# A change to a kernel

A Trainium2 kernel in raw Bass. Each change is traced through the code before it is run; then its result is given, and at the end why.

## The inputs

From the reference program:

~~~python
D_MODEL = 1024
BATCH = 1
SEQ = 1024
DEPTH = 1
DEC_BATCH = 8
DEC_SEQ = 4
PAST_LEN = 4096
PAGE_SIZE = 128
M_HEADS = 4
M_HEAD_DIM = D_MODEL // M_HEADS
M_WIDTH = M_HEADS * M_HEAD_DIM
M_CHUNK = 128
A_HEADS = 16
A_KV_HEADS = 4
A_GROUP = A_HEADS // A_KV_HEADS
A_HEAD_DIM = D_MODEL // A_HEADS
A_Q_WIDTH = A_HEADS * A_HEAD_DIM
A_KV_WIDTH = A_KV_HEADS * A_HEAD_DIM
WINDOW = 128
ROPE_DIM = A_HEAD_DIM // 4
ROPE_THETA = 500000.0
N_GROUPS = 4
EXPERTS_PER_GROUP = 8
N_EXPERTS = N_GROUPS * EXPERTS_PER_GROUP
TOP_K = 2
EXPERT_FF = D_MODEL // 4
MOE_BLOCK = 128
EPS = 1e-6
SPLITS = (M_WIDTH, M_WIDTH, M_WIDTH, M_WIDTH, 2 * M_HEADS, A_Q_WIDTH, A_KV_WIDTH, A_KV_WIDTH, D_MODEL, D_MODEL)
IN_WIDTH = sum(SPLITS)
kernel_name = 'hybrid_mlstm_swa_hmoe_step'
_drawn_inputs = setup_inputs
def setup_inputs(seed: int = 0) -> dict:
    key = jax.random.key(seed)
    ks = jax.random.split(key, 32)
    f32 = jnp.float32
    nrm = lambda k, shape, scale: jax.random.normal(k, shape, f32) * scale
    cache_rows = min(WINDOW, PAST_LEN)
    b_if = jnp.concatenate([
        nrm(ks[8], (DEPTH, M_HEADS), 0.1),
        jnp.broadcast_to(jnp.linspace(3.0, 6.0, M_HEADS, dtype=f32), (DEPTH, M_HEADS)) + nrm(ks[9], (DEPTH, M_HEADS), 0.1),
    ], axis=-1)
    return {
        'x_prompt': nrm(ks[0], (BATCH, SEQ, D_MODEL), 1.0),
        'x_sample': nrm(ks[1], (DEC_BATCH, DEC_SEQ, D_MODEL), 1.0),
        'state_C': nrm(ks[2], (DEPTH, DEC_BATCH, M_HEADS, M_HEAD_DIM, M_HEAD_DIM), 0.05),
        'state_n': nrm(ks[3], (DEPTH, DEC_BATCH, M_HEADS, M_HEAD_DIM), 0.05),
        'state_m': nrm(ks[4], (DEPTH, DEC_BATCH, M_HEADS), 1.0),
        'cache_k': nrm(ks[5], (DEPTH, DEC_BATCH, cache_rows, A_KV_HEADS, A_HEAD_DIM), 1.0),
        'cache_v': nrm(ks[6], (DEPTH, DEC_BATCH, cache_rows, A_KV_HEADS, A_HEAD_DIM), 1.0),
        'w_in': nrm(ks[7], (DEPTH, D_MODEL, IN_WIDTH), D_MODEL ** -0.5),
        'b_if': b_if,
        'norm_mix': 1.0 + nrm(ks[10], (DEPTH, D_MODEL), 0.05),
        'mlstm_norm': 1.0 + nrm(ks[11], (DEPTH, M_WIDTH), 0.05),
        'attn_sinks': nrm(ks[12], (DEPTH, A_HEADS), 0.5),
        'w_proj_a': nrm(ks[13], (DEPTH, M_WIDTH, D_MODEL), M_WIDTH ** -0.5),
        'w_proj_b': nrm(ks[14], (DEPTH, A_Q_WIDTH, D_MODEL), A_Q_WIDTH ** -0.5),
        'w_out': nrm(ks[15], (DEPTH, D_MODEL, D_MODEL), D_MODEL ** -0.5),
        'norm_ffn': 1.0 + nrm(ks[16], (DEPTH, D_MODEL), 0.05),
        'w_group': nrm(ks[17], (DEPTH, D_MODEL, N_GROUPS), D_MODEL ** -0.5),
        'b_group': nrm(ks[18], (DEPTH, N_GROUPS), 0.01),
        'w_router': nrm(ks[19], (DEPTH, D_MODEL, N_EXPERTS), D_MODEL ** -0.5),
        'b_router': nrm(ks[20], (DEPTH, N_EXPERTS), 0.01),
        'w_gate_e': nrm(ks[21], (DEPTH, N_EXPERTS, D_MODEL, EXPERT_FF), D_MODEL ** -0.5),
        'w_up_e': nrm(ks[22], (DEPTH, N_EXPERTS, D_MODEL, EXPERT_FF), D_MODEL ** -0.5),
        'w_down_e': nrm(ks[23], (DEPTH, N_EXPERTS, EXPERT_FF, D_MODEL), EXPERT_FF ** -0.5),
        'norm_final': 1.0 + nrm(ks[24], (D_MODEL,), 0.05),
    }
def setup_inputs(seed=0):
    import zlib
    import numpy as np
    out = dict(_drawn_inputs(seed))
    spreads = {}
    factors = {'attn_sinks': 7.528, 'b_group': 3.593, 'b_router': 3.135}
    for name, (base, spread) in spreads.items():
        noise = np.random.default_rng([zlib.crc32(name.encode()), seed]).standard_normal(out[name].shape)
        drawn = base * np.exp(spread * noise) if base else spread * noise
        out[name] = jnp.asarray(drawn.astype(out[name].dtype))
    for name, factor in factors.items():
        out[name] = (out[name] * factor).astype(out[name].dtype)
    return out
~~~

## The kernel

This version passes the check below. Parts that the changes do not touch are left out, as marked.

~~~python
from contextlib import ExitStack
import numpy as np
import concourse.bass as bass
from concourse import mybir
F32 = mybir.dt.float32
F32R = mybir.dt.float32r
BF16 = mybir.dt.bfloat16
I32 = mybir.dt.int32
U32 = mybir.dt.uint32
ALU = mybir.AluOpType
ACT = mybir.ActivationFunctionType
AX = mybir.AxisListType
D = 1024
KT = D // 128
TP = 1024
NPT = TP // 128
NB, DS = 8, 4
TS = NB * DS
T = TP + TS
NT = NPT + 1
NC = 352
NG = T // NC
MH, MD = 4, 256
AH, AG, AD = 16, 4, 64
WIN = 128
NX = 4
NGRP, EPG, NE, FF = 4, 8, 32, 256
CW = 256
CHUNK = KT * CW
NOVER = (2 * T) // 128
NBLK = NE + NOVER
# ... lines 32 to 47 left out
def rows(t):
    return 128 if t < NPT else TS
def build(nc, x_prompt, x_sample, state_C, state_n, state_m, cache_k, cache_v, w_in, b_if, norm_mix,
# ... lines 51 to 59 left out
    x2_d = nc.dram_tensor("x2_scratch", (T, D), F32, kind="Internal").ap()
# ... lines 61 to 63 left out
    yp = y_prompt[0]
    ys_out = y_sample.rearrange("b t d -> (b t) d")
# ... lines 66 to 73 left out
    with ctx:
        def sem(name):
            return ctx.enter_context(nc.semaphore(name))
        def alloc(stack, name, shape, dt=F32):
            return stack.enter_context(nc.sbuf_tensor(name, shape, dt))
# ... lines 79 to 90 left out
        def C(name, p=128):
            o, w = OFF[name]
            return cst[0:p, o:o + w]
        s1 = ExitStack()
        with s1:
# ... lines 96 to 139 left out
            with sc_:
                nd = alloc(sc_, "nd", [128, NT, MD + 1])
# ... lines 142 to 182 left out
        with s3:
            a3 = lambda n, s, dt=F32: alloc(s3, n, s, dt)
# ... lines 185 to 190 stand in the diff
                mixT = b3("mixT", [128, KT, T])
                sgt = [b3(f"sgt{i}", [128, T]) for i in range(2)]
                tmp3 = b3("tmp3", [128, NC])
        s4 = ExitStack()
        with s4:
            a4 = lambda n, s, dt=F32: alloc(s4, n, s, dt)
            idx = a4("idx", [128, 2, NBLK], I32)
            slot = a4("slot", [128, 2, NT], I32)
            wgt = a4("wgt", [128, 2, NT])
            ovt = a4("ovt", [1, 2, NOVER], I32)
            s4a = ExitStack()
            with s4a:
                b4 = lambda n, s, dt=F32: alloc(s4a, n, s, dt)
                x2 = b4("x2", [128, NT, D])
                s4n = ExitStack()
                with s4n:
                    gF = alloc(s4n, "gF", [128, D])
                    h2 = [alloc(s4n, f"h2{i}", [128, D]) for i in range(2)]
                OR = b4("OR", [128, 2 * NT, 128])
                b4("rest", [128, 3 * D - 2 * NT * 128])
                h2T = b4("h2T", [128, KT, 128])
                wr = b4("wr", [128, KT, 128])
                rb = b4("rb", [128, 36])
                LG = b4("LG", [128, NT, 8])
                LE = b4("LE", [128, NT, NE])
                m8 = b4("m8", [128, NT, 8])
                i8 = b4("i8", [128, NT, 8], U32)
                v8 = b4("v8", [128, NT, 8])
                j8 = b4("j8", [128, NT, 8], U32)
# ... lines 220 to 225 stand in the diff
                R = b4("R", [128, NT + 1, NE])
                RO = b4("RO", [128, 2, NT, NE])
                onesf = b4("onesf", [128, 128])
                cnt = b4("cnt", [128, 4, NE])
                thr = b4("thr", [128, 8])
                cmp8 = b4("cmp8", [128, NE, 8])
                cmpq = b4("cmpq", [128, 2 * NT, 8])
                ge = b4("ge", [128, NT, NGRP])
                sl = b4("sl", [128, 8, 2 * NT])
                ovf = b4("ovf", [1, 2, NOVER])
                cmp = b4("cmp", [1, NOVER, NE])
                OB = b4("OB", [128, 2 * NT, 2, NBLK])
                big = b4("big", [128, 1])
                emp = b4("emp", [128, 2, NBLK])
            s4b = ExitStack()
            with s4b:
                c4 = lambda n, s, dt=F32: alloc(s4b, n, s, dt)
                stg = stage + [c4(f"stg{i}", [128, CHUNK]) for i in range(4)]
                xg = [c4(f"xg{i}", [128, D]) for i in range(2)]
                xh = [c4(f"xh{i}", [128, KT, 128], F32R) for i in range(2)]
                xl = [c4(f"xl{i}", [128, KT, 128], F32R) for i in range(2)]
                ixs = [c4(f"ixs{i}", [128, 1], I32) for i in range(2)]
                dxs = [c4(f"dxs{i}", [128, 1], I32) for i in range(2)]
                sg_ = c4("sg_", [128, FF])
                hh = c4("hh", [128, FF])
# ... lines 251 to 263 stand in the diff
        WL = [w[:, :] for w in wlo] + [fl[:, i * CHUNK:(i + 1) * CHUNK] for i in range(4)]
        pb = [ctx.enter_context(nc.psum_tensor(f"pb{i}", [128, 512], F32)) for i in range(4)]
        pw = ctx.enter_context(nc.psum_tensor("pw", [128, 2, 512], F32))
        pq = ctx.enter_context(nc.psum_tensor("pq", [128, 2, 512], F32))
# ... lines 268 to 275 left out
        ld_x = [sem(f"ld_x{i}") for i in range(NX)]
# ... lines 277 to 346 left out
        ld_n = sem("ld_n")
# ... lines 348 to 350 left out
        f_tr = sem("f_tr")
# ... lines 352 to 354 left out
        q_sg = sem("q_sg")
        q_mm = sem("q_mm")
        q_ev = sem("q_ev")
        mx_hi = sem("mx_hi")
        mx_lo = sem("mx_lo")
        ld_x2 = sem("ld_xs")
# ... lines 361 to 367 left out
        st_h = [sem(f"st_h{i}") for i in range(2)]
        n_tr = sem("n_tr")
        n_tc = sem("n_tc")
        n_lg = sem("n_lg")
        n_lc = sem("n_lc")
        init_r = sem("init_r")
        r_v = sem("r_v")
# ... lines 375 to 382 stand in the diff
        e_xh = sem("e_xh")
        e_xl = sem("e_xl")
# ... lines 385 to 395 left out
        f_o = sem("f_o")
        st_f = [sem(f"st_f{i}") for i in range(NX)]
# ... lines 398 to 418 left out
        def tok(t):
            return slice(t * 128, t * 128 + rows(t))
# ... lines 421 to 440 left out
        def _(sp):
# ... lines 442 to 448 left out
            for t in range(NT):
                if t >= NX:
                    sp.wait_ge(x_n, t - NX + 1)
                sp.dma_start(xt[t % NX][0:rows(t), :], xrows(t)).then_inc(ld_x[t % NX], 16)
                if t == 0:
                    sp.dma_start(gB[:, :], norm_mix.to_broadcast([128, D])).then_inc(ld_c, 16)
# ... lines 455 to 491 left out
            def qkv(dst, src, sem_):
# ... lines 493 to 496 left out
                sp.dma_start(dst[:, ZK:ZO], src[:, ZK:ZO]).then_inc(sem_, 16)
            for i in range(4):
                for b in range(2):
                    sp.wait_ge(X_tr, BL(i, b - 2))
                    qkv(X[b], zt_d[tok(2 * i + b), :], ld_X[b])
                    if i == 1 and b == 0:
# ... lines 503 to 507 left out
                        for cache, dst in ((cache_k, kc), (cache_v, vc)):
                            sp.dma_start(dst[:, :, :], cache[0].rearrange("b w g d -> w b (g d)")).then_inc(ld_b, 16)
# ... lines 510 to 524 left out
            sp.dma_start(tng[:, :], mlstm_norm.to_broadcast([128, D])).then_inc(ld_n, 16)
            for n in range(2 * NT):
# ... lines 527 to 529 left out
                if n >= NX:
                    sp.wait_ge(f_tr, n - NX + 1)
                sp.dma_start(tin[n % NX][0:rows(t), :], (hm_d, o_d)[p][tok(t), :]).then_inc(ld_t[n % NX], 16)
# ... lines 533 to 535 left out
                if t == NT - 1:
                    for k in range(KT):
                        r = KT * p + k
                        if r >= 2:
                            sp.wait_ge(q_ev, 3 * (r - 1))
                        sp.dma_start(sgt[r % 2][:, :], zg_d[r * 128:(r + 1) * 128, :]).then_inc(ld_q[r % 2], 16)
# ... lines 542 to 550 stand in the diff
                sp.dma_start(wr[:, :, 0:NGRP], w_group[0].rearrange("(k p) n -> p k n", p=128)).then_inc(ld_r, 16)
                sp.dma_start(wr[:, :, NGRP:NGRP + NE], w_router[0].rearrange("(k p) n -> p k n", p=128)).then_inc(ld_r, 16)
# ... lines 553 to 558 left out
            for t in range(NT):
                sp.wait_ge(o_ev, 3 * NT + t + 1)
                sp.dma_start(x2_d[tok(t), :], x2[0:rows(t), t, :]).then_inc(st_x, 16)
            def expert_weights(e, par, n, back, ms=range(3)):
                for m in ms:
# ... lines 564 to 567 left out
                    sp.dma_start(stg[s][:, :].rearrange("p (k n) -> p k n", k=KT if m < 2 else 2), src
                                 ).then_inc(ld_w[s], 16)
            sp.wait_ge(r_v, R_END)
            sp.wait_ge(st_x, 16 * NT)
            for i in range(2):
# ... lines 573 to 582 stand in the diff
                    used_ = sp.value_load(ovt[0:1, 0, bass.ds(j, 1)], min_val=0, max_val=1)
                    e_ = sp.value_load(ovt[0:1, 1, bass.ds(j, 1)], min_val=0, max_val=NE - 1)
                    with sp.If(used_ > 0):
                        expert_weights(e_, 0, j * 3 + (N_MOE + 3 * NE), 3)
                    with sp.Else():
                        sp.nop()
            with sp.Else():
                sp.nop()
# ... lines 591 to 607 stand in the diff
        def _(pe):
            for s in (m_s1, m_qc, m_nu, m_cu, u_cu, w_use, X_tr, a_s, a_pt, a_pv,
                      e_xt, e_gu, e_ht, e_y):
                pe.sem_inc(s, AHEAD)
            ident = C("ident")
# ... lines 613 to 698 left out
            def s3(h, b):
                if b == 0:
                    pe.wait_ge(m_kb, h + 2)
                    pe.wait_ge(m_ce, K(h, NPT - 1))
# ... lines 703 to 707 left out
            def gate_columns():
                pe.wait_ge(gv_r, 1)
                for t in range(NT):
                    if t >= 2:
                        pe.wait_ge(gq_c, t - 1)
                    pe.transpose(AB[t % 2][0:rows(t), 0:128], gq[:, tok(t)], ident).then_inc(gq_t, 1)
                pe.wait_ge(gq_c, NT)
# ... lines 715 to 863 left out
            TB = [[pb[2], pb[3]], [pw[:, 0, :], pw[:, 1, :]]]
            pe.wait_ge(b_v, 2)
            for p in range(2):
                def transposed(t):
# ... lines 868 to 874 left out
                    transpose_tile(tin[n % NX], rows(t), TB[n % 2]).then_inc(f_tr, 1)
# ... lines 876 to 890 left out
            for c in range(4):
                for t in range(NT + 3 if c == 3 else NT):
                    q = NT * c + t
                    if t < NT:
# ... lines 895 to 898 left out
                        if c == 0:
                            pe.wait_ge(mx_lo, t + 1)
# ... lines 901 to 910 left out
                    if c == 3 and t >= 3:
                        u = t - 3
                        if u == 0:
                            pe.wait_ge(ld_r, 80)
                        pe.wait_ge(n_tc, u + 1)
                        if u >= 2:
                            pe.wait_ge(n_lc, u - 1)
                        for k in range(KT):
                            mm = pe.matmul(pq[0:rows(u), u % 2, 0:128], h2T[:, k, 0:rows(u)], wr[:, k, :],
                                           start=(k == 0), stop=(k == KT - 1))
                        mm.then_inc(n_lg, 1)
            pe.wait_ge(r_v, 2)
            pe.wait_ge(n_lc, NT)
            pe.matmul(pq[:, 0, 0:NT * NE], C("ustrict"), A[:, :, :].rearrange("p t e -> p (t e)"),
                      start=True, stop=False)
            pe.matmul(pq[:, 0, 0:NT * NE], onesf[:, :], Ac[:, 0:NT, :].rearrange("p t e -> p (t e)"),
                      start=False, stop=True)
            pe.matmul(pq[:, 1, 0:NE], onesf[:, :], Ac[:, NT, :], start=True, stop=True).then_inc(r_p, 1)
            pe.wait_ge(r_v, 3)
# ... lines 930 to 932 left out
            pe.wait_ge(r_v, R_END)
            def transposes_x(e, par, k):
                pe.wait_ge(e_x[par], k * 16 + 16)
# ... lines 936 to 1014 left out
        def _(act):
# ... lines 1016 to 1020 left out
            def copy(out, in_, scale=1.0):
                return act.activation(out, in_, ACT.Copy, scale=scale)
            def split_hi(n, st, sl, lds, back=2):
                act.wait_ge(ld_w[st], lds)
                act.wait_ge(w_use, W(n - back))
                copy(WH[sl], stg[st][:, :]).then_inc(w_hi, 1)
# ... lines 1027 to 1029 left out
            for t in range(NT + 2):
                if t < NT:
                    act.wait_ge(ld_x[t % NX], 16 * (t // NX + 1))
# ... lines 1033 to 1037 left out
                if t >= 2:
                    u = t - 2
                    act.wait_ge(x_t, u + 1)
                    for g in range(2):
                        i_ = copy(aTh[:, 4 * g:4 * g + 4, tok(u)],
                                  XB[u % 3][g].rearrange("p (a b) -> p a b", a=4)[:, :, 0:rows(u)])
                    i_.then_inc(x_hi, 1)
                if t == 2:
                    act.wait_ge(ld_g, 64)
                    copy(wifh[:, :, :], wif[:, :, :]).then_inc(gw_h, 1)
            split_hi(0, 0, 0, lds(0))
            for g in range(NG):
# ... lines 1050 to 1052 left out
                copy(gf[:, gsl], ZB[(g + 1) % 2][32:36, 0:NC]).then_inc(z_ev, 1)
# ... lines 1054 to 1065 left out
            def m_step(h, c):
# ... lines 1067 to 1071 left out
                if c < NT - 1:
                    act.wait_ge(m_cu, K(h, prev(c)))
                    copy(kw[c % 2][:, :], b[:, 256:512], scale=hcol[:, c, 3:4]).then_inc(m_kw, 1)
            def t1_step(h, c):
# ... lines 1076 to 1078 left out
                copy(t1[0:n, :], pq[0:n, 1, 0:MD + 1], scale=hcol[0:n, c, 1:2]).then_inc(m_t1, 1)
# ... lines 1080 to 1085 left out
            with act.Fori(0, MH) as h:
                split_hi(h * 4 + 1, 1, 1, lds(1, h, 4))
                for j in range(12):
                    m, ft, n_ = j // 6, j % 6 // 3, j % 3
                    act.wait_ge(z_mm, h * 30 + (G_M + 1 + j))
                    dst = (qT, kT)[m][:, ft, n_ * NC:(n_ + 1) * NC]
                    copy(dst, ZB[j % 2][:, 0:NC], scale=(1.0, MD ** -0.5)[m]).then_inc(z_ev, 1)
# ... lines 1093 to 1100 left out
                for j in range(18):
                    t, n = j % 9, rows(j % 9)
                    act.wait_ge(z_mm, h * 30 + (G_M + 13 + j))
                    if j < 9:
                        copy(v1[0:n, t, 0:MD], ZB[j % 2][0:n, 0:CW]).then_inc(z_ev, 1)
                    else:
                        act.wait_ge(z_st[t % 2], zst_h(h, t))
                        copy(zo[t % 2][0:n, :], ZB[j % 2][0:n, 0:CW]).then_inc(z_ev, 1)
# ... lines 1109 to 1116 left out
                    if j >= 9:
                        square(h, j - 9)
                        act.wait_ge(z_ev, h * 30 + (G_M + 13 + j))
                        act.dma_start(zt_d[tok(t), bass.ds(h * CW, CW)], zo[t % 2][0:n, :]).then_inc(z_st[t % 2], 16)
            with act.Fori(0, 3) as i:
                split_hi(i * 2 + (N_D + 1), 1, 1, lds(N_D + 1, i, 2))
                for j in range(18):
# ... lines 1124 to 1126 left out
                    copy(zo[j % 2][0:n, :], ZB[j % 2][0:n, 0:CW]).then_inc(z_ev, 1)
# ... lines 1128 to 1132 left out
            def filler_out(i, b, f):
                act.wait_ge(z_mm, i * 12 + (G_G + 6 * b + f + 1))
                act.wait_ge(zg_st[f % 2], i * 96 + 16 * (3 * b + f // 2 + 1))
                copy(go[f % 2][:, :], ZB[f % 2][:, 0:NC]).then_inc(z_ev, 1)
# ... lines 1137 to 1139 left out
            def exps(i, b, u):
# ... lines 1141 to 1144 left out
                for e in range(2):
                    h = 2 * u + e
                    i_ = act.activation(Pm[u % 2][:, e, :], Sm[u % 2][:, e, :], ACT.Exp, bias=nmx[:, h:h + 1],
                                        accum_out=den[:, h:h + 1])
                i_.then_inc(a_e, 1)
# ... lines 1150 to 1152 left out
            with act.Fori(0, NPT // 2) as i:
                for b in range(2):
# ... lines 1155 to 1159 left out
                    copy(kTs[b][:, :, :], pw[:, 0, 0:256].rearrange("p (j t) -> p j t", j=2)).then_inc(X_ev, 1)
# ... lines 1161 to 1169 left out
            for k in range(4):
                i_ = copy(kTc[:, :, 2 * k:2 * k + 2, :].rearrange("p g b w -> p b g w"),
                          pb[k][:, :].rearrange("p (b g w) -> p b g w", b=2, g=2))
            i_.then_inc(b_a, 1)
# ... lines 1174 to 1177 left out
            copy(kTn[:, :, :], pw[:, 0, 256:320].rearrange("p (g t) -> p g t", g=2)).then_inc(b_a, 1)
# ... lines 1179 to 1182 left out
            TB = [[pb[2], pb[3]], [pw[:, 0, :], pw[:, 1, :]]]
            for p in range(2):
                split_hi(N_PA + 4 * p + 1, 1, 1, lds(N_PA + 4 * p + 1))
                for t in range(NT + 1):
# ... lines 1187 to 1191 left out
                    if t >= 1:
                        u, k = n - 1, rows(t - 1)
                        act.wait_ge(f_tr, u + 1)
                        if u == NT:
                            act.wait_ge(q_mm, 24)
                        for g in range(2):
                            i_ = copy(aTh[:, 4 * g:4 * g + 4, tok(t - 1)],
                                      TB[u % 2][g].rearrange("p (a b) -> p a b", a=4)[:, :, 0:k]
                                      if u % 2 else TB[0][g][:, :].rearrange("p (a b) -> p a b", a=4)[:, :, 0:k])
                        i_.then_inc(f_hi, 1)
                for r in range(KT * p, KT * (p + 1)):
                    act.wait_ge(ld_q[r % 2], 16 * (r // 2 + 1))
                    act.activation(sgt[r % 2][:, :], sgt[r % 2][:, :], ACT.Sigmoid).then_inc(q_sg, 1)
# ... lines 1205 to 1210 left out
            for t in range(NT):
                copy(aTh[:, :, tok(t)], mixT[:, :, tok(t)]).then_inc(mx_hi, 1)
            for c in range(3):
                split_hi(N_WO + c + 1, (c + 1) % 2, (c + 1) % 2, lds(N_WO + c + 1))
            for t in range(NT + 1):
                if t < NT:
                    n = rows(t)
                    act.wait_ge(o_ev, 3 * NT + t + 1)
                    if t >= 2:
                        act.wait_ge(n_h, t - 1)
                        act.wait_ge(n_tr, t - 1)
                        act.wait_ge(st_h[t % 2], 16 * (t // 2))
                    act.activation(h2[t % 2][0:n, :], x2[0:n, t, :], ACT.Square,
                                   accum_out=ssum[0:n, t:t + 1]).then_inc(n_sq, 1)
                if t >= 1:
                    u = t - 1
                    act.wait_ge(n_tr, u + 1)
                    if u >= 1:
                        act.wait_ge(n_lg, u)
                    for g in range(2):
                        bank = TB[u % 2][g] if u % 2 else TB[0][g][:, :]
                        i_ = copy(h2T[:, 4 * g:4 * g + 4, 0:rows(u)],
                                  bank.rearrange("p (a b) -> p a b", a=4)[:, :, 0:rows(u)])
                    i_.then_inc(n_tc, 1)
            for m in range(2):
                split_hi(N_MOE + m, m, m, lds(N_MOE + m))
            act.wait_ge(r_v, 1)
# ... lines 1238 to 1242 left out
            def split_one(par, k, n, m, back):
# ... lines 1244 to 1246 left out
                copy(WH[s], stg[s][:, :]).then_inc(w_hi, 1)
# ... lines 1248 to 1250 left out
            def x_high(e, par):
                act.wait_ge(e_xt, E(e))
                for g in range(2):
                    i_ = copy(xh[par][:, 4 * g:4 * g + 4, :], TB[0][g][:, :].rearrange("p (a b) -> p a b", a=4))
                i_.then_inc(e_xh, 1)
            def h_high(e):
                act.wait_ge(e_ht, E(e))
                copy(hTh[:, :, :], pb[0][:, 0:256].rearrange("p (a b) -> p a b", a=2)).then_inc(e_hi, 1)
            def y_out(e, par, k):
                act.wait_ge(e_y, E(e))
                act.wait_ge(st_y[par], k * 16 + 16)
                copy(yo[par][:, :].rearrange("p (a n) -> p a n", a=2), pq[:, :, :]).then_inc(e_yc, 1)
# ... lines 1263 to 1272 left out
            act.wait_ge(r_v, R_END)
# ... lines 1274 to 1307 left out
        def _(ve):
# ... lines 1309 to 1313 left out
            def split_lo(n, st, sl):
                ve.wait_ge(w_hi, n + 1)
                ve.tensor_tensor(WL[sl], stg[st][:, :], WH[sl].bitcast(F32), ALU.subtract).then_inc(w_lo, 1)
# ... lines 1317 to 1336 left out
            for t in range(NT + 3):
# ... lines 1338 to 1343 left out
                if t >= 3:
                    u = t - 3
                    ve.wait_ge(x_hi, u + 1)
                    for g in range(2):
                        i_ = ve.tensor_tensor(aTl[:, 4 * g:4 * g + 4, tok(u)],
                                              XB[u % 3][g].rearrange("p (a b) -> p a b", a=4)[:, :, 0:rows(u)],
                                              aTh[:, 4 * g:4 * g + 4, tok(u)].bitcast(F32), ALU.subtract)
                    i_.then_inc(x_lo, 1)
# ... lines 1352 to 1356 left out
            def gates():
# ... lines 1358 to 1395 left out
                ve.tensor_tensor(chk(g2), mpre[:, 0, :].unsqueeze(2).to_broadcast([MH, NPT, 128]),
                                 chk(gM), ALU.subtract)
                ve.tensor_tensor(seq(g2), mpre[:, 1, :].unsqueeze(2).to_broadcast([MH, NB, DS]),
                                 seq(gM), ALU.subtract).then_inc(gv_s, 1)
                ve.tensor_tensor(chk(gf), chk(gi), chk(gM)[:, :, 127:128].to_broadcast([MH, NPT, 128]),
# ... lines 1401 to 1413 stand in the diff
                ve.wait_ge(hp_o, h + 1)
                ve.wait_ge(st_pc, h * 32 + 16)
                ve.tensor_scalar(nmh[:, :], nmrow[:, :], cst[0:MH, bass.ds(h + OFF["ident"][0], 1)], None,
                                 ALU.mult)
                for q in range(4):
                    i_ = ve.tensor_copy(hcol[:, :, q:q + 1], gcol[:, :, bass.ds(h + 32 * q, 1)])
# ... lines 1420 to 1425 left out
                ve.nop().then_inc(h_set, 1)
# ... lines 1427 to 1434 left out
            def numer(h, c):
# ... lines 1436 to 1440 left out
                ve.tensor_tensor(nd[0:n, c, :], pq[0:n, 0, 0:MD + 1], t1[0:n, :], ALU.add).then_inc(m_nd, 1)
# ... lines 1442 to 1450 left out
            def head_end(h):
# ... lines 1452 to 1468 left out
                ve.tensor_tensor(nd[:, :, 0:MD], nd[:, :, 0:MD], sc.unsqueeze(2).to_broadcast([128, NT, MD]),
                                 ALU.mult).then_inc(hp_o, 1)
            ve.sem_inc(hp_o, 1)
            with ve.Fori(0, MH) as h:
                split_lo(h * 4 + 1, 1, 1)
                with ve.If(h < 1):
# ... lines 1475 to 1482 stand in the diff
                                          C("bmq").rearrange("p (b t) -> p b t", b=NB), ALU.mult)
                i_.then_inc(m_qm, 1)
                split_lo(h * 4 + 3, 1, 1)
# ... lines 1486 to 1593 left out
            for p in range(4):
                ve.tensor_copy(sPT[:, p, 0:2, :], pb[p][:, 0:256].rearrange("p (k t) -> p k t", k=2))
                i_ = ve.tensor_copy(sPT[0:TS, p, 2, :], pb[p][0:TS, 256:384])
            i_.then_inc(b_v, 1)
# ... lines 1598 to 1605 left out
            TB = [[pb[2], pb[3]], [pw[:, 0, :], pw[:, 1, :]]]
# ... lines 1607 to 1611 left out
            for p in range(2):
                split_lo(N_PA + 4 * p + 1, 1, 1)
                for t in range(NT + 1):
# ... lines 1615 to 1617 left out
                    if t >= 1:
                        u, k = n - 1, rows(t - 1)
                        ve.wait_ge(f_hi, u + 1)
                        for g in range(2):
                            bank = TB[u % 2][g] if u % 2 else TB[0][g][:, :]
                            i_ = ve.tensor_tensor(aTl[:, 4 * g:4 * g + 4, tok(t - 1)],
                                                  bank.rearrange("p (a b) -> p a b", a=4)[:, :, 0:k],
                                                  aTh[:, 4 * g:4 * g + 4, tok(t - 1)].bitcast(F32), ALU.subtract)
                        i_.then_inc(f_lo, 1)
                for c in range(4):
                    for f in range(6):
# ... lines 1629 to 1631 left out
                        ve.wait_ge(q_sg, r + 1)
# ... lines 1633 to 1640 left out
                        if f == 1 and c > 0:
                            n = N_PA + 4 * p + c + 1
                            split_lo(n, n % 2, n % 2)
            for t in range(NT):
                ve.wait_ge(mx_hi, t + 1)
                ve.tensor_tensor(aTl[:, :, tok(t)], mixT[:, :, tok(t)], aTh[:, :, tok(t)].bitcast(F32), ALU.subtract
# ... lines 1647 to 1652 stand in the diff
            def logits(t):
                n = rows(t)
                ve.wait_ge(n_lg, t + 1)
                ve.tensor_tensor(LG[0:n, t, 0:NGRP], pq[0:n, t % 2, 0:NGRP], rb[0:n, 0:NGRP], ALU.add)
                ve.tensor_tensor(LE[0:n, t, :], pq[0:n, t % 2, NGRP:NGRP + NE], rb[0:n, NGRP:NGRP + NE], ALU.add
# ... lines 1658 to 1682 left out
            def bc(a, shape, *at):
                for k in at:
                    a = a.unsqueeze(k)
                return a.to_broadcast(shape)
            gidx, w2, dv, xv_, pg, nm = (r1[:, k, :] for k in range(6))
            io = C("iota")
# ... lines 1689 to 1712 left out
            ve.tensor_tensor(dv, v8[:, :, 1], v8[:, :, 0], ALU.subtract).then_inc(r_v, 1)
# ... lines 1714 to 1717 left out
            for k in range(2):
                ve.tensor_tensor(O[:, k, :, :], bc(io[:, 0:NE], [128, NT, NE], 1), bc(ee[:, k, :], [128, NT, NE], 2),
                                 ALU.is_equal)
            ve.drain()
            for k in range(2):
                ve.tensor_tensor(O[:, k, :, :], O[:, k, :, :], bc(C("valid"), [128, NT, NE], 2), ALU.mult)
# ... lines 1724 to 1735 stand in the diff
            ve.tensor_scalar(w2, xv_, 1.0, None, ALU.add)
            ve.drain()
# ... lines 1738 to 1741 left out
            ve.tensor_tensor(wgt[:, 1, :], wgt[:, 0, :], xv_, ALU.mult)
            ve.wait_ge(r_p, 1)
            ve.tensor_copy(R[:, 0:NT, :], pq[:, 0, 0:NT * NE].rearrange("p (t e) -> p t e", t=NT))
            ve.tensor_copy(R[:, NT, :], pq[:, 1, 0:NE])
            ve.drain()
            ve.tensor_tensor(cmp8[:, :, :], bc(R[:, NT, :], [128, NE, 8], 2), bc(thr[:, :], [128, NE, 8], 1), ALU.is_gt)
            ve.tensor_tensor(RO[:, :, :, :], O[:, :, :, :], bc(R[:, 0:NT, :], [128, 2, NT, NE], 1), ALU.mult)
            ve.drain()
            ov, incl, base, seen = (cnt[:, k, :] for k in range(4))
            ve.tensor_reduce(ov, cmp8[:, :, :], AX.X, ALU.add)
            slv = lambda k: sl[:, k, :]
            r_, b_, q_, rr, blk, t0, mq, place = (slv(k) for k in range(8))
# ... lines 1754 to 1773 left out
            ve.scalar_tensor_tensor(out=t0, in0=b_, scalar=float(NE - 1), in1=q_, op0=ALU.add, op1=ALU.add)
            ve.tensor_scalar(mq, q_, 1.0, None, ALU.min)
            ve.drain()
            ve.tensor_tensor(t0, t0, e_, ALU.subtract)
            ve.drain()
            ve.tensor_tensor(t0, t0, mq, ALU.mult)
            ve.drain()
            ve.tensor_tensor(blk, t0, e_, ALU.add)
            ve.drain()
            ve.tensor_reduce(place, ro, AX.X, ALU.add)
            for k in range(2):
                ve.wait_ge(st_h[k], 16 * ((NT + 1 - k) // 2))
            ve.tensor_tensor(OR[:, :, :], bc(io, [128, 2 * NT, 128], 1), bc(rr, [128, 2 * NT, 128], 2), ALU.is_equal)
            for k in range(2):
                ve.tensor_tensor(OB[:, :, k, :], bc(io[:, 0:NBLK], [128, 2 * NT, NBLK], 1),
                                 bc(blk, [128, 2 * NT, NBLK], 2), ALU.is_equal)
            ve.drain()
            ve.tensor_tensor(place, place, r_, ALU.add)
            ve.drain()
            ve.scalar_tensor_tensor(out=t0.rearrange("p (k t) -> p k t", k=2), in0=place.rearrange(
                "p (k t) -> p k t", k=2), scalar=1.0, in1=bc(C("valid"), [128, 2, NT], 1), op0=ALU.add, op1=ALU.mult)
            ob = OB[:, :, 0, :].rearrange("p (k t) b -> p k t b", k=2)
            for k in range(2):
                ve.tensor_tensor(ob[:, k], ob[:, k], bc(C("tokid"), [128, NT, NBLK], 2), ALU.mult)
            ve.drain()
            ve.tensor_tensor(OB[:, :, 1, :], OB[:, :, 1, :], bc(t0, [128, 2 * NT, NBLK], 2), ALU.mult
                             ).then_inc(r_v, 1)
            ve.tensor_copy(slot[:, :, :].rearrange("p k t -> p (k t)"), place)
            ve.tensor_scalar(big[:, :], C("tokid")[:, 0:1], float(2 ** 17), None, ALU.add)
            ve.tensor_tensor(cmp[:, :, :], bc(incl[0:1], [1, NOVER, NE], 1), bc(io[0:1, 0:NOVER], [1, NOVER, NE], 2),
                             ALU.is_le)
            ve.tensor_scalar(ovf[:, 0, :], io[0:1, 0:NOVER], incl[0:1, NE - 1:NE], None, ALU.is_lt)
# ... lines 1806 to 1820 left out
            ve.nop().then_inc(r_v, 1)
# ... lines 1822 to 1830 left out
            def x_low(e, par):
                ve.wait_ge(e_xh, E(e))
                for g in range(2):
                    i_ = ve.tensor_tensor(xl[par][:, 4 * g:4 * g + 4, :],
                                          TB[0][g][:, :].rearrange("p (a b) -> p a b", a=4),
                                          xh[par][:, 4 * g:4 * g + 4, :].bitcast(F32), ALU.subtract)
                i_.then_inc(e_xl, 1)
# ... lines 1838 to 1861 left out
            with ve.If(any_ > 0):
                with ve.Fori(0, NOVER) as j:
# ... lines 1864 to 1870 left out
                    with ve.Else():
                        ve.nop()
# ... lines 1873 to 1879 stand in the diff
                    ve.wait_ge(ld_x[t % NX], LXF(t))
                    ve.wait_ge(f_y[t % NX], 32 * (t // NX + 1))
                    for k, y in enumerate((y1, y2)):
                        i_ = ve.scalar_tensor_tensor(out=x[0:n, :], in0=y[t % NX][0:n, :],
# ... lines 1884 to 1886 left out
                            ve.drain()
                    i_.then_inc(f_a, 1)
# ... lines 1889 to 1894 stand in the diff
                    ve.wait_ge(n_sq, NT + t + 1)
                    ve.tensor_scalar(msq[0:rows(t), t:t + 1], ssum[0:rows(t), t:t + 1], 1.0 / D, EPS,
                                     ALU.mult, ALU.add).then_inc(n_ms, 1)
        @block.gpsimd
        def _(gp):
# ... lines 1900 to 1915 left out
            with gp.Fori(0, MH) as h:
                gp.wait_ge(m_ce, K(h, NPT - 1))
# ... lines 1918 to 1936 left out
                gp.dma_start(hm_d[0:TP, bass.ds(h * MD, MD)].rearrange("(t p) e -> p t e", p=128),
                             nd[:, 0:NPT, 0:MD]).then_inc(st_hm, 16)
                gp.dma_start(hm_d[TP:T, bass.ds(h * MD, MD)], nd[0:TS, NPT, 0:MD]).then_inc(st_hm, 16)
# ... lines 1940 to 1954 left out
            gp.wait_ge(ld_n, 16)
# ... lines 1956 to 1963 left out
            for t in range(NT + 1):
# ... lines 1965 to 1969 left out
                if t >= 1:
                    u = t - 1
                    gp.wait_ge(n_h, u + 1)
                    gp.dma_start(h2_d[tok(u), :], h2[u % 2][0:rows(u), :]).then_inc(st_h[u % 2], 16)
            def column(k, e):
                return idx[:, k, e:e + 1] if isinstance(e, int) else idx[:, k, bass.ds(e, 1)]
            def gather(e, par):
                gp.wait_ge(e_xt, E(e - 2))
                gp.tensor_copy(ixs[par][:, :], column(0, e)
                               ).then_inc(e_ix, 1)
                gp.wait_ge(e_ix, e + 1)
                gp.sem_inc(carry[2], 1)
                gp.indirect_dma_start(out=xg[par][:, :], out_offset=None, in_=h2_d,
                                      in_offset=bass.IndirectOffsetOnAxis(ap=ixs[par][:, 0:1], axis=0),
                                      bounds_check=T - 1, oob_is_err=False).then_inc(e_x[par], 16)
# ... lines 1985 to 1991 left out
                                      oob_is_err=False).then_inc(st_y[par], 16)
            gp.wait_ge(r_v, R_END)
            gp.wait_ge(st_x, 16 * NT)
            for i in range(2):
                gp.wait_ge(st_h[i], 16 * ((NT + 1 - i) // 2))
            for x in xg:
                gp.memset(x[:, :], 0.0)
            gp.drain()
            gather(0, 0)
            gather(1, 1)
            gather(2, 0)
            with gp.Fori(0, NE // 2 - 2) as i:
                gather(2 * i + 3, 1)
                store_y(2 * i, 0)
                gather(2 * i + 4, 0)
                store_y(2 * i + 1, 1)
            gather(NE - 1, 1)
# ... lines 2009 to 2102 left out
~~~

## The check

Each version is built for the chip and then run in the instruction-level simulator with its race detector on. The run must end, and the outputs must be finite and agree with the reference within bounds. A version can fail by a data race, a semaphore race, a deadlock, NaN or inf, wrong values, a read of memory that it has not written, or a refusal by the build. The simulator fills memory that was never written with NaN and refuses most reads of bytes that still belong to an earlier tile. The race detector takes semaphore waits and drains, with what follows from them, as order. Queue order serves between TensorE's matmuls and transposes, except in the row-tile case below; on another engine it does not order a compute instruction's write after an earlier compute instruction's read, whatever the distance. It also counts as data races, when nothing orders them, two engines on one PSUM bank and 32-partition quadrant, reads included; two matmuls from different row tiles of one tiling mode into one bank and quadrant; and two Pool instructions in which different Q7 cores both read or both write the same 16 partitions, the cores being counted from each operand's start partition. A wait on an engine's compute instruction covers its earlier compute instructions. Most reads of SBUF or PSUM bytes last written under another tensor's name are refused, padding included.

## Change 1, to the kernel above

~~~diff
--- before.py
+++ after.py
@@ -185,6 +185,7 @@
             s3b = ExitStack()
             with s3b:
                 b3 = lambda n, s, dt=F32: alloc(s3b, n, s, dt)
+                b3("pad3", [128, 2 * NBLK + 4 * NT + 2 * NOVER])
                 tng = b3("tng", [128, D])
                 tt = [b3(f"tt{i}", [128, D]) for i in range(2 * NX)]
                 tin, tmo = tt[0::2], tt[1::2]
@@ -220,6 +221,9 @@
                 r1 = b4("r1", [128, 16, NT])
                 gmk = b4("gmk", [128, NT, NGRP])
                 ee = b4("ee", [128, 2, NT])
+                smk = b4("smk", [128, NE, NT])
+                Ae = b4("Ae", [128, NE, NT])
+                cum = b4("cum", [128, NE, NT])
                 O = b4("O", [128, 2, NT, NE])
                 A = b4("A", [128, NT, NE])
                 Ac = b4("Ac", [128, NT + 1, NE])
@@ -251,13 +255,13 @@
                 hTh = c4("hTh", [128, 2, 128], F32R)
                 hTl = c4("hTl", [128, 2, 128], F32R)
                 yo = [c4(f"yo{i}", [128, D]) for i in range(2)]
+                xr = [c4(f"xr{i}", [128, D]) for i in range(NX)]
             s4c = ExitStack()
             with s4c:
                 d4 = lambda n, s, dt=F32: alloc(s4c, n, s, dt)
-                xr = [d4(f"xr{i}", [128, D]) for i in range(NX)]
+                gE = d4("gE", [128, D])
                 y1 = [d4(f"y1{i}", [128, D]) for i in range(NX)]
                 y2 = [d4(f"y2{i}", [128, D]) for i in range(NX)]
-                gE = d4("gE", [128, D])
         fh = aTh[:, :, :].rearrange("p k t -> p (k t)")
         fl = aTl[:, :, :].rearrange("p k t -> p (k t)")
         WH = [w[:, :] for w in whi] + [fh[:, i * CHUNK:(i + 1) * CHUNK] for i in range(4)]
@@ -375,8 +379,8 @@
         r_a = sem("r_a")
         r_p = sem("r_p")
         st_x = sem("st_x")
+        e_ix = sem("e_ix")
         m_end = sem("m_end")
-        e_ix = sem("e_ix")
         e_dx = sem("e_dx")
         e_x = [sem(f"e_x{i}") for i in range(2)]
         e_xt = sem("e_xt")
@@ -542,9 +546,11 @@
                         if k % 2 == 1:
                             c = k // 2 + 2
                             weights(N_PA + 4 * p + c, cols(proj[p + c // 4], (c % 4) * CW))
-            sp.wait_ge(mx_lo, NT)
+            sp.wait_ge(f_tr, 2 * NT)
+            sp.wait_ge(q_sg, 2 * KT)
             for t in range(NT):
                 sp.dma_start(x2[0:rows(t), t, :], xrows(t)).then_inc(LX2(t)[0], 16)
+            sp.wait_ge(mx_lo, NT)
             sp.dma_start(gF[:, :], norm_ffn.to_broadcast([128, D])).then_inc(ld_r, 16)
             sp.wait_ge(init_r, 1)
             with nc.allow_non_contiguous_dma(reason="36 columns"):
@@ -573,10 +579,17 @@
                 sp.wait_ge(st_h[i], 16 * ((NT + 1 - i) // 2))
             sp.wait_ge(w_lo, W(N_MOE - 1))
             expert_weights(0, 0, N_MOE, 3, ms=[2])
+            sp.wait_ge(e_x[0], 16)
             with sp.Fori(0, NE // 2 - 1) as i:
                 expert_weights(2 * i + 1, 1, i * 6 + (N_MOE + 3), 6)
                 expert_weights(2 * i + 2, 0, i * 6 + (N_MOE + 6), 6)
             expert_weights(NE - 1, 1, N_MOE + 3 * (NE - 1), 6)
+            def x_again(t):
+                if t >= NX:
+                    sp.wait_ge(st_f[t % NX], 16 * (t // NX))
+                sp.dma_start(xr[t % NX][0:rows(t), :], x2_d[tok(t), :]).then_inc(ld_x[t % NX], 16)
+            for t in range(NX):
+                x_again(t)
             any_ = sp.value_load(ovt[0:1, 0, 0:1], min_val=0, max_val=1)
             with sp.If(any_ > 0):
                 with sp.Fori(0, NOVER) as j:
@@ -591,17 +604,12 @@
                 sp.nop()
             sp.wait_ge(m_end, 1)
             sp.dma_start(gE[:, :], norm_final.unsqueeze(0).to_broadcast([128, D])).then_inc(ld_n, 16)
-            for t in range(-NX, NT):
-                if t >= 0:
-                    sp.wait_ge(f_o, t + 1)
-                    dst = yp[tok(t), :] if t < NPT else ys_out
-                    sp.dma_start(dst, xr[t % NX][0:rows(t), :]).then_inc(st_f[t % NX], 16)
-                u = t + NX
-                if u < NX or (t >= 1 and u - 1 < NT):
-                    u = u if u < NX else u - 1
-                    if u >= NX:
-                        sp.wait_ge(st_f[u % NX], 16 * (u // NX))
-                    sp.dma_start(xr[u % NX][0:rows(u), :], x2_d[tok(u), :]).then_inc(ld_x[u % NX], 16)
+            for t in range(NT):
+                sp.wait_ge(f_o, t + 1)
+                dst = yp[tok(t), :] if t < NPT else ys_out
+                sp.dma_start(dst, xr[t % NX][0:rows(t), :]).then_inc(st_f[t % NX], 16)
+                if 1 <= t <= NT - NX:
+                    x_again(t + NX - 1)
             for i in range(NX):
                 sp.wait_ge(st_f[i], 16 * ((NT - 1 - i) // NX + 1))
         @block.tensor
@@ -1401,13 +1409,14 @@
                                  ALU.subtract)
                 ve.tensor_tensor(seq(gf), seq(gi), seq(gM)[:, :, DS - 1:DS].to_broadcast([MH, NB, DS]),
                                  ALU.subtract).then_inc(gv_s, 1)
+            def gate_columns():
                 ve.wait_ge(gi_r, 3)
                 ve.nop().then_inc(gv_r, 1)
                 for t in range(NT):
                     ve.wait_ge(gq_t, t + 1)
                     ve.tensor_copy(gcol[0:rows(t), t, :], AB[t % 2][0:rows(t), 0:128]).then_inc(gq_c, 1)
                 ve.drain()
-                ve.memset(nd[:, :, :], 0.0)
+                ve.memset(nd[:, NT - 1, :], 0.0)
                 ve.drain()
             def head_set(h):
                 ve.wait_ge(m_t1, M(h, -1))
@@ -1475,8 +1484,12 @@
                     gates()
                 with ve.Else():
                     ve.nop()
+                split_lo(h * 4 + 2, 0, 0)
+                with ve.If(h < 1):
+                    gate_columns()
+                with ve.Else():
+                    ve.nop()
                 head_set(h)
-                split_lo(h * 4 + 2, 0, 0)
                 ve.wait_ge(z_ev, h * 30 + (G_M + 12))
                 for d in range(2):
                     i_ = ve.tensor_tensor(qTm[:, d, :, :], qT[:, d, TP:T].unsqueeze(1).to_broadcast([128, NB, TS]),
@@ -1647,6 +1660,8 @@
                                  ).then_inc(mx_lo, 1)
             ve.wait_ge(mx_lo, NT)
             ve.memset(wr[:, :, :], 0.0).then_inc(init_r, 1)
+            ve.memset(smk[:, :, 1:NT], 1.0)
+            ve.memset(smk[:, :, 0:1], 0.0)
             ve.memset(LG[:, :, :], -3e38)
             ve.memset(LE[:, :, :], 0.0)
             ve.memset(onesf[:, :], 1.0)
@@ -1724,12 +1739,13 @@
             ve.memset(Ac[:, 0, :], 0.0)
             ve.drain()
             ve.tensor_tensor(A[:, :, :], O[:, 0, :, :], O[:, 1, :, :], ALU.add)
-            ve.drain()
-            for t in range(NT):
-                i_ = ve.tensor_tensor(Ac[:, t + 1, :], Ac[:, t, :], A[:, t, :], ALU.add)
-                if t < NT - 1:
-                    ve.drain()
-            i_.then_inc(r_v, 1)
+            ve.tensor_tensor(Ae[:, :, :], O[:, 0, :, :].rearrange("p t e -> p e t"),
+                             O[:, 1, :, :].rearrange("p t e -> p e t"), ALU.add)
+            ve.drain()
+            flat = lambda a: a[:, :, :].rearrange("p e t -> p (e t)")
+            ve.tensor_tensor_scan(flat(cum), flat(smk), flat(Ae), 0.0, ALU.mult, ALU.add)
+            ve.drain()
+            ve.tensor_copy(Ac[:, 1:NT + 1, :], cum[:, :, :].rearrange("p e t -> p t e")).then_inc(r_v, 1)
             ve.tensor_scalar(thr[:, :], io[:, 0:8], 128.0, 128.0, ALU.mult, ALU.add)
             ve.wait_ge(r_a, 1)
             ve.tensor_reduce(pg, ge[:, :, :], AX.X, ALU.add)
@@ -1873,7 +1889,6 @@
             with ve.Else():
                 ve.nop()
                 ve.nop()
-            ve.wait_ge(ld_n, 32)
             for t in range(NT + 1):
                 if t < NT:
                     n, x = rows(t), xr[t % NX]
@@ -1889,6 +1904,8 @@
                 if t >= 1:
                     u, n, x = t - 1, rows(t - 1), xr[(t - 1) % NX]
                     ve.wait_ge(n_rs, NT + u + 1)
+                    if u == 0:
+                        ve.wait_ge(ld_n, 32)
                     ve.scalar_tensor_tensor(out=x[0:n, :], in0=x[0:n, :], scalar=rstd[0:n, u:u + 1],
                                             in1=gE[0:n, :], op0=ALU.mult, op1=ALU.mult).then_inc(f_o, 1)
                 if t < NT:
~~~

### Trace

1. The diff hunk by hunk.
- `pad3` goes first in the s3b stack: 2·48 + 4·9 + 2·16 = 164 words per partition.
- s4a gains `smk`, `Ae`, `cum`, each [128, 32, 9], which is 288 words.
- `xr` (4 × 1024 words) moves from s4c to the end of s4b. `gE` becomes first in s4c, ahead of `y1` and `y2`.
- The creation of `e_ix` swaps place with `m_end`.
- SP loads x2 after `f_tr` 18 and `q_sg` 16. The `mx_lo` wait now follows the loads.
- SP waits `e_x[0]` 16 before the expert loop. The first four `xr` loads come before the overflow part, and the final loop is rewritten.
- VectorE gates are split: `split_lo(h*4+2,0,0)` stands before the new `gate_columns()`, and the memset of `nd` shrinks to tile 8.
- `smk` is set by two memsets. A scan replaces the nine-step prefix sum.
- VectorE waits `ld_n` 32 only at u = 0.

2. Does early x2 overwrite anything live? In s3 nothing printed is allocated before s3b, and s4 starts from the same base. The a4 tensors take 96 + 18 + 18 + 32 = 164 words, the size of `pad3`. So x2 (9·1024 = 9216 words) lies on `tng` (1024) plus eight `tt` tiles (8192) and ends where `mixT` begins. Whether the allocator rounds 72-byte tensors is not in the printed lines. Taken in words, the fit is exact.

3. Are the readers of `tng` and `tt` finished? `transpose_tile(tin[n % NX], ...).then_inc(f_tr, 1)` runs for n = 0..17, so `f_tr` 18 means every transpose has read its `tin`. A `tin` tile that goes through the steps that use `tng` and `tmo` is transposed after them; those lines are left out, but the transpose consumes their result. The q_sg wait adds that ACT has passed all its `ld_q` waits (2·8 = 16 sigmoids). That helps if `LX2` reuses those semaphores, a line not printed. Neither wait can cycle: SP has already issued all 18 `tin` loads and 16 `sgt` loads.

4. `gF` starts in the old `mixT`. Its load remains behind `sp.wait_ge(mx_lo, NT)`, and `mx_lo` is raised by VectorE's last read of `mixT`, itself behind `mx_hi`. Closed.

5. Does `sp.wait_ge(e_x[0], 16)` admit two sources? gather(0,0) and gather(2,0) both raise `e_x[0]`. gather(2,0) first waits `e_xt` E(0), which PE raises only after its own wait `e_x[par]` ≥ 16. The first 16 therefore come from gather 0 alone. The Trainium skill's DMA page warns that two DMAs in flight on one semaphore can mix their partial counts; here the second is not issued until the first has all landed. As for a cycle, gather 0 needs `r_v`, `st_x` and `st_h`, none of which waits on SP beyond this point.

6. `xr` in s4b. The printed s4b tensors before it are stg 8192, xg 2048, xh and xl 4096, ixs/dxs 4, sg_/hh 512, hTh/hTl 512, yo 2048, or 17412 words; `xr` brings 21508. s4a comes to about 21375 with its new 864. The total of outer tensors cannot be formed. `xr` overlays s4a tensors such as `OB` and `RO`. SP has waited `r_v` R_END and all of `st_x` before `x_again(0)`, so x2_d is written and the routing that read those tensors has ended. `xr` shares no bytes with live expert buffers.

7. s4c now reaches 1024 + 4096 + 4096 = 9216 words, which covers the four stg tiles and `xg[0]`. `gE` is loaded behind `m_end`, as the first `xr` was. The gathers into `y1` and `y2` are in lines left out, and the diff does not change their waits.

8. Final SP loop. Trip 0 stores tile 0. Trip 1 waits `f_o` 2, stores tile 1, then `x_again(4)` waits `st_f[0]` 16, met by tile 0's store. Trip 5 issues `x_again(8)`, waiting `st_f[0]` 32, met by tiles 0 and 4. Trip 6 onward only stores. VectorE raises `f_o` t+1 in its trip t+1, which first loads tile t+1; for t = 3 that is tile 4, issued in SP trip 1. No cycle. Final `st_f` waits are unchanged, 48 for slot 0 and 32 for the others.

9. With `ld_n` moved, VectorE trip 0 reads `xr[0]` under `ld_x` and y under `f_y`. `gE` is first read at t = 1, u = 0, after `ld_n` 32. Closed by that line.

10. The gate split. `gates()` ends with `gv_s`, and whoever raises `gi_r` starts from that, so moving `gi_r` later starves nobody. Could `split_lo(2)` block first? It needs `w_hi` 3, which needs weight 0 used by PE (j = 0..5). In the old order VectorE did gate columns before `split_lo(2)`, so PE's `gate_columns` must precede PE's use of weight 2. Whether it precedes the q and k matmuls is in lines left out; if it did, ACT's third split could wait on it and a cycle would form. The printed lines do not show that. WL[0] reuse is covered, since ACT's `split_hi` waits `w_use` W(n-2) before `w_hi`.

11. `nd`: `numer` writes `nd[0:n, c, :]` with n = 128 for tiles 0..7 and 32 for tile 8, all 257 columns. `head_end` reads all partitions of all nine tiles. Only tile 8's partitions 32..127 need the memset, and `nd[:, NT - 1, :]` is that tile, followed by a drain.

12. The scan. `smk` is 1 except 0 at t = 0, so flattened over (e t) the state is multiplied by 0 at each expert's start: cum[e,0] = Ae[e,0], cum[e,1] = cum[e,0] + Ae[e,1], up to t = 8. The copy puts cum[e,t] in Ac[t+1,e], the old recurrence; row 0 is the memset. Drains stand between O and Ae, Ae and the scan, the scan and the copy. The `smk` memsets are earlier with many drains between. The two inputs start in one quadrant, so the held/hang case in the Trainium skill's Vector engine page does not arise. Counts are small integers, exact in fp32. Is `r_v` still right? One increment replaces one, on the last write to Ac; PE's `r_v` 2 wait covers A too.

13. `smk` lies in old `mixT` bytes. Its memsets follow `ve.wait_ge(mx_lo, NT)`, after ACT's reads (`mx_hi`) and VectorE's own. Closed.

14. Weighing. No certain fault is found. The riskiest new access is the early x2 load over `tng` and `tt`, closed by `sp.wait_ge(f_tr, 2 * NT)` and by the 164-word pad that keeps it off `mixT`. What remains are unseen places: allocator rounding and the position of PE's `gate_columns`. The forecast is that this version will pass.

Verdict before the run: it passes the check (chance of passing: 80 in 100).

### Result

The version failed with a data race.

~~~text
RaceCondition: Single-core race (core 0)
READ(mixT) without proper synchronization with prior op WRITE(x2) that updates ld_xs to 64, but this READ only waited on ld_xs >= 0. The prior op is SDMA packets on HWDGE queue of SP (qSPDynamicHW) engines 0,1,2,3,4,5,6,7,8,9,10,11,12,13,14,15 (#199 on engine 0).
Prior Instruction I-372 :  SP DMACopy out=[dt.float32@x2_set+8192:[[9216, 32], [1, 1024]]] in=[dt.float32@in_x_sample_set:[[1024, 32], [1, 1024]]] queue=qSPDynamicHW mode=Copy oob_is_err=True cce_op=AluOpType.bypass single_packet=False ant_dge_precooked=True  update:S[ld_xs]+=16
Current Instruction I-7502 : ACT Activation wait:S[q_ev]>=48 out=[dt.float32r@aTh_set:[[8448, 128], [1056, 8], [1, 128]]] in=[dt.float32@mixT_set:[[8448, 128], [1056, 8], [1, 128]], 0, 1, 0] func=ActivationFunctionType.Copy  update:S[mx_hi]++1
~~~

## Trying a fix

The message sets SP's load of `x2` tile 8 (offset 8192, 32 partitions) against ACT's copy from `mixT` into `aTh`, which waited on `q_ev` 48 and not on `ld_xs`. That load now stands above `sp.wait_ge(mx_lo, NT)`, so nothing orders it with that copy from `mixT`. Step 2 took the fit in words as exact and left the rounding open. `idx`, `slot`, `wgt` and `ovt` are four allocations of 384, 72, 72 and 128 bytes; `pad3` is one of 656. If each is rounded up, likely to 32 bytes or more, the four take 704 and `pad3` takes 672. `x2` then starts 32 bytes past `tng`, and its tile 8 ends inside `mixT`. The single pad set this off. One repair is to keep `mixT` behind the end of `x2`. Four pads of the a4 shapes take the same rounding, whatever it is, and keep the early load.

~~~diff
--- before.py
+++ after.py
@@ -186,5 +186,8 @@
             with s3b:
                 b3 = lambda n, s, dt=F32: alloc(s3b, n, s, dt)
-                b3("pad3", [128, 2 * NBLK + 4 * NT + 2 * NOVER])
+                b3("pad3i", [128, 2, NBLK])
+                b3("pad3s", [128, 2, NT])
+                b3("pad3w", [128, 2, NT])
+                b3("pad3o", [1, 2, NOVER])
                 tng = b3("tng", [128, D])
                 tt = [b3(f"tt{i}", [128, D]) for i in range(2 * NX)]
~~~

With four pads of the same shapes and element size, `tng` and `x2` start at one address, and `mixT` starts where `x2` ends. The pads add at most some tens of bytes to s3b, which by printed sizes stays smaller than s4a. The run had reached the mixing phase, so the split of the gates completed. The scan, the early `xr` loads and the final loop were not yet tested, nor is the use of `tmo` printed; these are the remaining risks. Chance of passing: 87 in 100.

The patched version passed the check.

The pass confirms that keeping `mixT` behind the end of `x2` cures the fault, with the early loads and their waits unchanged; the patched version was not run on a chip. It does not show which rounding the allocator uses: the 704 and 672 bytes rest on a rounding to 32 bytes, which no printed line gives. It does show that the fit depends on how the space is divided into allocations, since the four pads hold the same 656 bytes as the one. It gives up only a little space in s3b. One pad with a margin that covers the rounding would also keep `mixT` behind `x2`.

## Why change 1 failed

The deciding rule is the check's: only waits and drains, with what follows from them, order a DMA against another engine's access to the same bytes. `f_tr` 18 and `q_sg` 16 say nothing about the readers of `mixT`. Before the change, `sp.wait_ge(mx_lo, NT)` stood ahead of the `x2` loads and protected these bytes.

A chip could be harmed (not run): the engines are unsynchronized per the Trainium skill's overview, so the load can replace `mixT` values before ACT reads them.

The trace in hindsight. Step 2 went wrong. Its "Taken in words, the fit is exact" is true of the payload only. It noted that rounding of 72-byte tensors was not printed, then took payload sizes for addresses. Its "ends where `mixT` begins" is false, and step 14 leaned on it: "by the 164-word pad that keeps it off `mixT`".

The printed code showed a placement with no spare byte, in which four allocations are matched by one. Any rounding of `slot` or `wgt` beyond what the pad itself gains puts the tail of `x2` in `mixT`. The next question was then which wait covers the readers of `mixT`. Step 3 asked only about readers of `tng` and `tt`.

Step 4 kept the `mx_lo` argument for `gF` alone, though the same wait had covered the tail of `x2` until the move.

Step 10 left open whether PE's `gate_columns` could close a cycle. The failing run had already reached the copies of `mixT`, which come after the gates, and the patched version ran to the end.

To carry over. When a load is moved ahead of a wait and relies on a pad to keep two reused allocations apart, check the pad in allocated bytes, per-tensor rounding included. A zero margin is enough where the pads repeat the other side's allocations one for one, as in the patch. Where they do not and the rounding is not known, take the neighbour as possibly overlapped and ask which wait covers its readers and writers.
